# A change to a kernel

A Trainium2 kernel in raw Bass. Each change is traced through the code before it is run; then its result is given, and at the end why.

## The inputs

From the reference program:

~~~python
D_MODEL = 1024
BATCH = 1
SEQ = 512
DEPTH = 2
MIX_A = 512
MLSTM_HEADS = 4
MLSTM_DH = MIX_A // MLSTM_HEADS
MLSTM_CHUNK = 128
CONV_K = 4
MIX_B = D_MODEL - MIX_A
S5_GROUP = 16
S5_GROUPS = MIX_B // S5_GROUP
S5_STATE = 64
DT_MIN = 1e-3
DT_MAX = 1e-1
IN_A = 4 * MIX_A + 2 * MLSTM_HEADS + MIX_B
NSA_HEADS = 16
NSA_KV = 4
NSA_DH = D_MODEL // NSA_HEADS
KV_W = NSA_KV * NSA_DH
CMP_BLOCK = 32
CMP_STRIDE = 16
CMP_HIDDEN = 256
SEL_BLOCK = 64
SEL_TOPK = 16
WINDOW = 512
NSA_QBLOCK = 32
IN_C = D_MODEL + 6 * KV_W + 3 * NSA_HEADS
FORCE = 1e9
REL_BUCKETS = 32
REL_MAX_DIST = 128
MOE_GROUPS = 4
MOE_PER_GROUP = 4
MOE_EXPERTS = MOE_GROUPS * MOE_PER_GROUP
MOE_HIDDEN = 256
MOE_TOPK = 2
N_EVEN = (DEPTH + 1) // 2
N_ODD = DEPTH // 2
EPS = 1e-6
NEG = -1e30
kernel_name = 'hybrid_mlstm_s5_nsa_hmoe'
~~~

The reference program's inputs, by name, type and shape:

~~~text
x: float32 [1, 512, 1024]
c: float32 [1, 1024]
rel_bias: float32 [32, 16]
ada_w: float32 [2, 2, 1024, 3072]
ada_b: float32 [2, 2, 3072]
norm_g: float32 [2, 2, 1024]
final_g: float32 [1024]
a_w_in: float32 [1, 1024, 2568]
a_conv: float32 [1, 4, 1024]
a_b_i: float32 [1, 4]
a_b_f: float32 [1, 4]
a_head_g: float32 [1, 512]
s5_lam_re: float32 [1, 32, 64]
s5_lam_im: float32 [1, 32, 64]
s5_log_dt: float32 [1, 32]
s5_b_re: float32 [1, 32, 64, 16]
s5_b_im: float32 [1, 32, 64, 16]
s5_c_re: float32 [1, 32, 16, 64]
s5_c_im: float32 [1, 32, 16, 64]
s5_d: float32 [1, 32, 16]
s5_glu_w: float32 [1, 32, 16, 16]
s5_glu_b: float32 [1, 32, 16]
a_w_out: float32 [1, 1024, 1024]
n_w_in: float32 [1, 1024, 2608]
n_b_gate: float32 [1, 48]
n_cmp_pos: float32 [1, 2, 32, 64]
n_cmp_w1: float32 [1, 2, 2048, 256]
n_cmp_b1: float32 [1, 2, 256]
n_cmp_w2: float32 [1, 2, 256, 64]
n_cmp_b2: float32 [1, 2, 64]
n_w_out: float32 [1, 1024, 1024]
r_grp_w: float32 [2, 1024, 4]
r_grp_b: float32 [2, 4]
r_exp_w: float32 [2, 1024, 4, 4]
r_exp_b: float32 [2, 4, 4]
e_w_gate: float32 [2, 16, 1024, 256]
e_w_up: float32 [2, 16, 1024, 256]
e_w_down: float32 [2, 16, 256, 1024]
~~~

## The kernel

This version passes the check below. Parts that the changes do not touch are left out, as marked.

~~~python
from contextlib import ExitStack
import numpy as np
import concourse.bass as bass
from concourse import mybir
F32 = mybir.dt.float32
U32 = mybir.dt.uint32
ALU = mybir.AluOpType
ACT = mybir.ActivationFunctionType
AX = mybir.AxisListType
P = 128
T = 512
D = 1024
KD = D // P
# ... lines 14 to 16 left out
G5, S5P, S5C = 32, 64, 16
TAU = 8
NCH = T // TAU
NPW = TAU + 1
NH, NKV, R, DH = 16, 4, 4, 64
# ... lines 22 to 26 left out
EPS = 1e-6
# ... lines 28 to 33 left out
PB = 128
CC = 256
PI = float(np.pi)
C1 = 6.28125
# ... lines 38 to 45 stand in the diff
for _h in range(MH):
    STAGES += [("ml_h", 1 + NT + 2)] + [(f"ada1_{_h + 1}", 1)]
# ... lines 48 to 67 left out
for _n, (_, _i, _b) in enumerate(STEPS):
# ... lines 69 to 87 left out
def expert_chunks(l):
    out = []
# ... lines 90 to 96 stand in the diff
          + expert_chunks(0) + [("nin", 0, 0), ("nin", 0, 1)]
          + [x for c in range(8) for x in (("ada", 3, c), ("nin", 0, c + 2))]
# ... lines 99 to 101 left out
PLACE, LAST = {}, {}
# ... lines 103 to 122 left out
def dims(ap, *free, off=0):
    return bass.AP(tensor=ap.tensor, offset=ap.offset + off, ap=[list(ap.ap[0])] + [list(f) for f in free])
def build(nc, a, onehot, out):
# ... lines 126 to 128 left out
    with ExitStack() as ctx:
# ... lines 130 to 135 left out
        xT = sb("xT", [P, KD, T])
        hT = sb("hT", [P, KD, T])
        mixT = sb("mixT", [P, KD, T])
        arena = sb("arena", [P, 27136])
        ident = sb("ident", [P, P])
        ones = sb("ones", [P, P])
        par = sb("par", [P, 128 + 96])
        mod = sb("mod", [P, 4, 24])
        amul = sb("amul", [P, KD])
        sil = sb("sil", [P, KD])
        rstd = sb("rstd", [P, T])
        small = sb("small", [P, 96])
        def region(start, shape, parts=P, of=arena):
            n = int(np.prod(shape))
            ap = of[0:parts, start:start + n]
            if len(shape) == 1:
                return ap
            letters = "abcde"[:len(shape)]
            return ap.rearrange(f"p ({' '.join(letters)}) -> p {' '.join(letters)}",
                                **{x: s for x, s in zip(letters[1:], shape[1:])})
        Mt = region(0, [G5, P])
        ET = region(4096, [G5, P])
        Vaug = region(4096, [NT, MH, 129])
        F9 = region(8192, [G5, NPW, S5C])
        twc = region(12800, [G5, NCH])
        tws = region(14848, [G5, NCH])
        hmx = region(12800, [NT, MH, P])
        uk = region(16896, [G5, TAU, S5C])
        uk2 = region(16896, [TAU, MA], parts=NCH)
        Gk = region(16896, [G5, P], parts=16)
        ea = region(16896, [G5, NCH])
        za = region(18944, [G5, NCH])
# ... lines 168 to 170 left out
        Ba = region(20992, [G5, S5C])
        Bb = region(21504, [G5, S5C])
        Ca = region(22016, [G5, S5C])
        Cb = region(22528, [G5, S5C])
        Bba = region(23040, [G5, S5C])
        Bbb = region(23552, [G5, S5C])
        pc = region(24064, [G5, NPW])
        ps = region(24352, [G5, NPW])
        pt = region(24640, [G5, NPW])
        crow = region(25088, [2, 4, P])
        lrow = region(26112, [2, P], parts=32)
        s5s = region(26368, [16, G5])
        Ea = region(0, [G5, TAU, S5C], of=mixT[:, :, :].rearrange("p a b -> p (a b)"))
        so = region(0, [NT, MA], of=mixT[:, :, :].rearrange("p a b -> p (a b)"))
        F9f = region(8192, [G5, NPW * S5C])
# ... lines 186 to 214 left out
        Pw = region(20488, [4, T])
# ... lines 216 to 221 stand in the diff
        w2k = region(24968, [2, P])
# ... lines 223 to 226 left out
        tab = region(6144, [NH], parts=33)
# ... lines 228 to 232 left out
        frs = region(4096, [1024], parts=NH)
        osb = region(8192, [NT, D])
        wif = sb("wif", [P, KD, 8])
        gluc = region(7184, [G5, S5C])
        blk = region(7696, [TAU])
        vecs = sb("vecs", [P, 8])
        d5 = sb("d5", [16, G5])
        glub = sb("glub", [P, G5])
# ... lines 241 to 244 left out
        ct1 = region(2 * (T + 3), [T], of=misc)
# ... lines 246 to 249 left out
        sgn = sb("sgn", [P, 1])
        tokn = sb("tokn", [P, NT])
        jj = sb("jj", [P, P])
# ... lines 253 to 255 left out
        wsem = [sem(f"chunk_in{i}") for i in range(NSLOT + NXS)]
# ... lines 257 to 263 stand in the diff
                 "qk_ready", "v_ready", "so_ready", "arg_ready", "dexp_ready", "w_ready", "hm_ready",
                 "mixh_ready", "mix_ready", "x_upd", "dve_chain", "act_chain", "pool_chain", "dbg_out",
# ... lines 266 to 271 left out
        S = {n: sem(n) for n in names}
        xg_in = [sem(f"xg_in{i}") for i in range(4)]
        def bank(stage, i=0):
            return banks[TILE[(stage, i)][0]]
        def wait_full(eng, stage, i=0):
            b, nth = TILE[(stage, i)]
            eng.wait_ge(full[b], nth + 1)
        def wait_bank(eng, stage, i=0):
            b, nth = TILE[(stage, i)]
            if nth:
                eng.wait_ge(free[b], nth)
        def wait_read(eng, stage, i=0):
            b, nth = TILE[(stage, i)]
            eng.wait_ge(free[b], nth + 1)
        def fsem(stage, i=0):
            return full[TILE[(stage, i)][0]]
        def rsem(stage, i=0):
            return free[TILE[(stage, i)][0]]
        block = ctx.enter_context(nc.Block())
        def chunk(kind, m, c):
            s = PLACE[(kind, m, c)][0]
            return ring[:, s, :, :] if s < NSLOT else xring[s - NSLOT]
        @block.sync
        def _(sp):
# ... lines 296 to 320 left out
            for kind, m, c in CHUNKS:
                s, count, former = PLACE[(kind, m, c)]
                if s >= NSLOT and (m, s) not in in_arena:
                    in_arena.add((m, s))
                    sp.wait_ge(S["x_upd"], KD * (2 * m + 1))
                if former:
                    k0, m0, c0 = former
                    if k0 == "cw":
                        sp.wait_ge(S["cw_used"], 2 * m0 + c0 + 1)
                    elif k0 == "ada" and m0 == 3:
                        sp.wait_ge(S["ada_sum"], 24 + c0 + 1)
                    elif k0 == "ada":
                        sp.wait_ge(ada_used, 12 * m0 + c0 + 1)
                    else:
                        wait_full(sp, *LAST_TILE[(k0, m0, c0)])
                dst = chunk(kind, m, c)
                w = src[kind](m, c)
                if kind == "ed":
                    dst = dst.rearrange("p k c -> p (k c)").rearrange("p (k c) -> p k c", c=D)
                w = w.rearrange("(p k) c -> p k c" if kind in ("eg", "eu") else "(k p) c -> p k c", p=P)
                sp.dma_start(dst, w).then_inc(wsem[s], 16)
            for t in range(NT):
                sp.wait_ge(S["out_ready"], 2 * t + 2)
                sp.dma_start(out[0, t * P:(t + 1) * P, :], osb[:, t, :]).then_inc(S["out_sem"], 16)
            sp.wait_ge(S["out_sem"], 16 * NT)
        def wait_chunk(eng, kind, m, c):
            s, count, _ = PLACE[(kind, m, c)]
            eng.wait_ge(wsem[s], 16 * count)
# ... lines 349 to 352 left out
        def _(pe):
            mm, tr = nc.tensor.matmul, nc.tensor.transpose
            pe.wait_ge(S["const_ready"], 1)
            pe.wait_ge(S["x_in"], 16 * NT)
# ... lines 357 to 361 left out
            wait_bank(pe, "param")
            pe.wait_ge(S["raw_in"], RAW_IN)
            b = bank("param")
            tr(b[:, 0:128], raw[:, 0, :], ident[:, :])
# ... lines 366 to 371 stand in the diff
                    last = tr(bank("ct", s)[:, t * P:(t + 1) * P], crow[:, s, t, :], ident[:, :])
                last.then_inc(fsem("ct", s), 1)
            for i in range(2):
                wait_bank(pe, "fvec", i)
                if i == 0:
# ... lines 377 to 428 stand in the diff
                    for t in range(NT):
# ... lines 430 to 434 left out
            def ch_proj(stage, kind, m, cs, first=0):
                for n, c in enumerate(cs):
                    wait_chunk(pe, kind, m, c)
                    for j in range(2):
                        i = first + 2 * n + j
                        wait_bank(pe, stage, i)
                        for k in range(KD):
                            last = mm(bank(stage, i)[:, :], chunk(kind, m, c)[:, k, j * P:(j + 1) * P], hT[:, k, :],
                                      start=(k == 0), stop=(k == KD - 1))
# ... lines 444 to 449 stand in the diff
                for q in range(4):
                    last = tr(bank("u2", i)[0:NCH, q * P:(q + 1) * P],
# ... lines 452 to 457 stand in the diff
                last = tr(bank("ut", g // 8)[:, (g % 8) * NCH:(g % 8 + 1) * NCH],
# ... lines 459 to 470 stand in the diff
                    wait_bank(pe, "s5_e1", g // 8)
                    pe.wait_ge(S["ug_ready"], 4)
                    pe.wait_ge(S["et_ready"], 8)
                last = mm(bank("s5_e1", g // 8)[:, (g % 8) * NCH:(g % 8 + 1) * NCH], ET[:, g, :], Ug[:, g, :],
                          start=True, stop=True)
                if g % 8 == 7:
                    last.then_inc(fsem("s5_e1", g // 8), 1)
            for i in range(4):
                wait_bank(pe, "s5_eb", i)
                pe.wait_ge(S["ea_ready"], i + 1)
                mm(bank("s5_eb", i)[:, :], perm[:, :], ea[:, 8 * i:8 * i + 8, :].rearrange("p a b -> p (a b)"),
                   start=True, stop=True).then_inc(fsem("s5_eb", i), 1)
# ... lines 483 to 511 left out
            for i in range(8):
                st, ii = ("s5_k", i) if i < 4 else ("s5_t", i - 4)
# ... lines 514 to 740 left out
            for n in range(NI + 3):
# ... lines 742 to 762 left out
                if n >= 3:
# ... lines 764 to 768 left out
                    if b == 0:
                        half = 128 * (hp % 2)
# ... lines 771 to 792 left out
        def _(act):
            AC = nc.scalar.activation
            cnt = [0]
            def link(ins):
                cnt[0] += 1
                ins.then_inc(S["act_chain"], 1)
                act.wait_ge(S["act_chain"], cnt[0])
# ... lines 800 to 807 left out
            act.wait_ge(S["const_ready"], 1)
            for s, r, ap in rows:
                d(raw[r:r + ap.shape[0], s, :], ap).then_inc(S["raw_in"], 16)
            for half in range(2):
# ... lines 812 to 860 stand in the diff
                AC(rstd[:, :], rstd[:, :], ACT.Sqrt).then_inc(S["sqrt_ready"], 1)
# ... lines 862 to 879 stand in the diff
            AC(grow[:, 2, :], grow[:, 2, :], ACT.Ln, bias=1.0).then_inc(S["act_gate"], 1)
            act.wait_ge(S["arg_ready"], 2)
            AC(grow[:, 1, :], grow[:, 1, :], ACT.Exp).then_inc(S["act_gate"], 1)
            def conv_tile(st, i, n):
                wait_full(act, st, i)
                if n >= 2:
                    act.wait_ge(S["conv_ready"], n - 1)
                AC(cpad[:, n % 2, 3:], bank(st, i)[:, :], ACT.Copy).then_inc(S["cpad_ready"], 1)
                act.wait_ge(S["cpad_ready"], n + 1)
                nc.scalar.nop().then_inc(rsem(st, i), 1)
            def conv_sig(n):
# ... lines 891 to 893 left out
                AC(ct1[:, :], qkT[:, n, :], ACT.Sigmoid).then_inc(S["sig_ready"], 1)
# ... lines 895 to 900 stand in the diff
                   ACT.Copy).then_inc(S["ea_ready"], 1)
                act.wait_ge(S["ea_ready"], i + 1)
                nc.scalar.nop().then_inc(rsem("s5_e1", i), 1)
            for n in range(4, 8):
                conv_tile("qk2", n - 4, n)
# ... lines 906 to 1079 left out
            for i in range(8):
                wait_full(act, "xo", i)
                AC(osb[:, i // 2, (i % 2) * T:(i % 2 + 1) * T], bank("xo", i)[:, :], ACT.Copy).then_inc(S["out_ready"], 1)
        @block.vector
        def _(dve):
            V = nc.vector
            cnt = [0]
            def link(ins):
                cnt[0] += 1
                ins.then_inc(S["dve_chain"], 1)
# ... lines 1090 to 1122 stand in the diff
                link(V.tensor_scalar(t, x, 1.0 / (2 * PI), MAGIC, ALU.mult, ALU.add))
                link(V.tensor_scalar(t, t, MAGIC, None, ALU.subtract))
                for part in (C1, C2, C3):
                    link(V.tensor_scalar(c, t, -part, None, ALU.mult))
                    link(V.tensor_tensor(x, x, c, ALU.add))
                link(V.tensor_scalar(x, x, 3.1415925, -3.1415925, ALU.min, ALU.max))
                link(V.tensor_scalar(c, x, -1.0, None, ALU.mult))
                link(V.tensor_tensor(c, x, c, ALU.max))
# ... lines 1131 to 1136 stand in the diff
            signal(S["dve_s5"])
            dve.wait_ge(S["act_s5"], 4)
# ... lines 1139 to 1155 left out
            link(V.tensor_tensor(t1, t1, t2, ALU.subtract))
# ... lines 1157 to 1168 stand in the diff
            bB = dims(Bbb[:, 0, :], [S5C, G5], [0, TAU], [1, S5C])
            t4 = Mt.rearrange("p g (t c) -> p g t c", t=TAU)
            link(V.tensor_tensor(Ea, pcr, bA, ALU.mult))
# ... lines 1172 to 1232 stand in the diff
            link(V.tensor_scalar(li, bank("gates", 0)[0:4, :], vecs[0:4, 0:1], None, ALU.add))
            signal(rsem("gates", 0))
            wait_full(dve, "gates", 1)
            link(V.tensor_scalar(lf, bank("gates", 1)[0:4, :], vecs[0:4, 1:2], None, ALU.add))
            signal(rsem("gates", 1))
# ... lines 1238 to 1243 stand in the diff
            link(V.tensor_tensor_scan(sc, nM, lf, 0.0, ALU.mult, ALU.add))
            link(V.tensor_tensor(A, li, sc, ALU.subtract))
# ... lines 1246 to 1270 left out
                link(V.tensor_tensor(f2(za[:, sl]), bank("s5_eb", i)[:, :], f2(tws[:, sl]), ALU.mult))
                signal(rsem("s5_eb", i))
# ... lines 1273 to 1291 left out
            dve.wait_ge(S["glu_in"], 16 * TAU)
            for i in range(4):
# ... lines 1294 to 1297 left out
                if i == 0:
                    ada_part(1, 0)
                wait_full(dve, "s5_glu", i)
# ... lines 1301 to 1307 stand in the diff
                sl = slice(8 * i, 8 * i + 8)
                link(V.tensor_tensor(f2(Ug[:, sl]), f2(za[:, sl]), f2(ea[:, sl]), ALU.mult))
                signal(S["ys_ready"])
            for i in range(8):
                st, ii = ("s5_k", i) if i < 4 else ("s5_t", i - 4)
                wait_full(dve, st, ii)
                link(V.tensor_copy(uk2[:, :, 64 * i:64 * i + 64].rearrange("p t (g c) -> p g t c", c=S5C),
                                   bank(st, ii)[0:NCH, :].rearrange("p (g t c) -> p g t c", t=TAU, c=S5C)))
                signal(rsem(st, ii))
# ... lines 1317 to 1655 left out
        def _(pool):
            G = nc.gpsimd
            cnt = [0]
            def link(ins):
                cnt[0] += 1
                ins.then_inc(S["pool_chain"], 1)
                pool.wait_ge(S["pool_chain"], cnt[0])
# ... lines 1663 to 1678 left out
            link(G.iota(tokn[:, :], pattern=[[P, NT]], base=-4096, channel_multiplier=1,
                        allow_small_or_imprecise_dtypes=True))
# ... lines 1681 to 1691 stand in the diff
            pool.wait_ge(S["st_ready"], 1)
# ... lines 1693 to 1700 left out
            pool.dma_start(headg[:, :], a["a_head_g"].rearrange("o g -> (o g)").partition_broadcast(P)).then_inc(S["headg_in"], 16)
# ... lines 1702 to 1747 left out
            pool.dma_start(b2v[:, :], a["n_cmp_b2"][0, 1].partition_broadcast(P)).then_inc(S["nsa_in"], 16)
            pool.dma_start(bng[:, :], a["n_b_gate"][0].partition_broadcast(P)).then_inc(S["nsa_in"], 16)
            pool.wait_ge(S["f_out"], 16)
            pool.wait_ge(S["x_upd"], 2 * KD)
            for p in range(0, P, REP):
                pool.dma_start(biasT[p:p + REP, :, :],
                               bass.AP(tensor=bias_d.tensor, offset=bias_d.offset + P - 1 - p,
                                       ap=[[1023, REP], [REP * 1024, NH], [1, T]])).then_inc(S["bias_in"], 16)
            ada_sums(3)
# ... lines 1757 to 1764 stand in the diff
    ratio = np.log(np.maximum(dist, 1).astype(np.float32) / np.float32(exact)) / np.float32(np.log(MAXD / exact))
# ... lines 1766 to 1768 left out
def kernel(**inputs):
# ... lines 1770 to 1778 left out
    onehot = nc.dram_tensor("in_onehot", [33, 1024], F32, kind="ExternalInput").ap()
# ... lines 1780 to 1783 left out
~~~

## The check

Each version is built for the chip and then run in the instruction-level simulator with its race detector on. The run must end, and the outputs must be finite and agree with the reference within bounds. A version can fail by a data race, a semaphore race, a deadlock, NaN or inf, wrong values, a read of memory that it has not written, or a refusal by the build. The simulator fills memory that was never written with NaN and refuses most reads of bytes that still belong to an earlier tile.

## Change 1, to the kernel above

~~~diff
--- before.py
+++ after.py
@@ -38,8 +38,9 @@
 C2 = float(np.float32(2 * np.pi - C1))
 C3 = float(2 * np.pi - C1 - C2)
 MAGIC = 12582912.0
-STAGES = [("x", KD), ("param", 1), ("ct", 2), ("fvec", 2), ("ada0", 1), ("s5_e", 8), ("s5_g", 8), ("norm0", 1),
-          ("u", 4), ("u2", 8), ("ut", 4), ("gates", 2), ("qk", 4), ("s5_e1", 4), ("s5_eb", 4), ("qk2", 4),
+STAGES = [("x", KD), ("param", 1), ("adap", 1), ("norm0", 1), ("adap", 1), ("ct", 2), ("fvec", 2), ("adap", 2), ("ada0", 1),
+          ("u", 4), ("adap", 2), ("ada0g", 1), ("gates", 2), ("s5_e", 8), ("u2", 8), ("s5_g", 8), ("ut", 4), ("qk", 4),
+          ("s5_e1", 4), ("s5_eb", 4), ("qk2", 4),
           ("s5_zb", 4), ("s5_y", 4), ("v", 8), ("ada1_0", 1), ("s5_glu", 4), ("o", 8), ("s5_k", 4), ("s5_t", 4),
           ("gcol", 1)]
 STAGES += [("ml_h", 4)]
@@ -90,7 +91,8 @@
     for e in range(NI2 + 1):
         out += [(w, l, e) for w in ("eg", "eu") if e < NI2] + [("ed", l, e - 1)] * (e > 0)
     return out
-CHUNKS = ([("ada", 0, c) for c in range(12)] + [("ain", 0, c) for c in (8, 9, 0, 1, 2, 3, 4, 5)]
+CHUNKS = ([("ada", 0, c) for c in range(8)] + [("ain", 0, 8), ("ain", 0, 9)] + [("ada", 0, c) for c in range(8, 12)]
+          + [("ain", 0, c) for c in (0, 1, 2, 3, 4, 5)]
           + [("ada", 1, 0), ("ada", 1, 1), ("ain", 0, 6), ("ain", 0, 7)] + [("ada", 1, c) for c in range(2, 12)]
           + [("aout", 0, 0), ("aout", 0, 1), ("ada", 2, 0), ("ada", 2, 1), ("aout", 0, 2), ("aout", 0, 3)]
           + [("ada", 2, c) for c in range(2, 12)]
@@ -216,6 +218,8 @@
         PTc = region(22536, [4, T])
         Pr = region(16384, [3, 2, T])
         PTr = region(19456, [3, 2, T])
+        arow = region(6160, [2, 2, CC])
+        silz = region(7184, [KD, 32])
         oh = region(5120, [1024], parts=33)
         chid = region(22536, [2, 2, NKV, 32])
         wng = region(24584, [KD, 48])
@@ -257,7 +261,7 @@
         ada_used = sem("ada_used")
         full = [sem(f"bank_full{i}") for i in range(8)]
         free = [sem(f"bank_free{i}") for i in range(8)]
-        names = ["x_in", "raw_in", "small_in", "const_ready", "x_ready", "par_ready", "sil_ready", "mod_ready",
+        names = ["x_in", "raw_in", "dt_in", "c_in", "small_in", "angle", "pool_s5", "twiddle", "rows_ready", "rows_used", "const_ready", "x_ready", "par_ready", "sil_ready", "mod_ready",
                  "pow_ready", "e_ready", "et_ready", "g_ready", "m_in", "sq_ready", "h_part", "h_ready",
                  "uk_ready", "ug_ready", "act_s5", "dve_s5", "ea_ready", "za_ready", "xs_ready", "y_ready",
                  "ys_ready", "glu_in", "glu_ready", "gates_ready", "gcol_ready", "cpad_ready", "conv_ready", "sig_ready",
@@ -366,6 +370,51 @@
             tr(b[:, 128:224], raw[0:96, 1, :], ident[0:96, 0:96])
             tr(b[:, 224:256], lrow[:, 0, :], ident[0:32, 0:32])
             tr(b[:, 256:288], lrow[:, 1, :], ident[0:32, 0:32]).then_inc(fsem("param"), 1)
+            def ada_rows(q):
+                wait_bank(pe, "adap", q)
+                pe.wait_ge(S["sil_ready"], 1)
+                b = bank("adap", q)
+                for c in (2 * q, 2 * q + 1):
+                    wait_chunk(pe, "ada", 0, c)
+                    o = CC * (c % 2)
+                    for k in range(KD):
+                        g = k % 4
+                        last = mm(b[32 * g:32 * g + 32, o:o + CC], silz[:, k, :], chunk("ada", 0, c)[:, k, :],
+                                  start=(k < 4), stop=(k >= 4), skip_group_check=True)
+                    last.then_inc(ada_used, 1)
+                nc.tensor.nop().then_inc(fsem("adap", q), 1)
+            def ada_columns(q, stage):
+                if q in (0, 4):
+                    wait_bank(pe, stage)
+                pe.wait_ge(S["rows_ready"], q + 1)
+                for j in range(4):
+                    last = mm(bank(stage)[:, 4 * q + j:4 * q + j + 1], arow[:, q % 2, j // 2, P * (j % 2):P * (j % 2) + P],
+                              ones[:, 0:1], start=True, stop=True)
+                last.then_inc(S["rows_used"], 1)
+            def ada(m, chunks, stage, i=0):
+                wait_bank(pe, stage, i)
+                pe.wait_ge(S["sil_ready"], 1)
+                for c in chunks:
+                    w = chunk("ada", m, c)
+                    pe.wait_ge(S["ada_sum"], 12 * (m - 1) + c + 1)
+                    for j in range(2):
+                        last = mm(bank(stage, i)[:, 2 * c + j:2 * c + j + 1], w[:, 0, j * P:(j + 1) * P],
+                                  ones[:, 0:1], start=True, stop=True)
+                    last.then_inc(ada_used, 1)
+                mm(bank(stage, i)[:, 32:33], ones[:, :], sil[:, 0:1], start=True, stop=True).then_inc(fsem(stage, i), 1)
+            def ada_part(m, q):
+                ada(m, (2 * q, 2 * q + 1), f"ada{m}_{q}")
+            def norm(m):
+                wait_bank(pe, f"norm{m}")
+                b = bank(f"norm{m}")
+                for k in range(KD):
+                    pe.wait_ge(S["sq_ready"], KD * m + k + 1)
+                    last = mm(b[:, :], ones[:, :], hT[:, k, :], start=(k == 0), stop=(k == KD - 1))
+                last.then_inc(fsem(f"norm{m}"), 1)
+            ada_rows(0)
+            norm(0)
+            ada_rows(1)
+            pe.wait_ge(S["c_in"], 16 * 4)
             for s in range(2):
                 wait_bank(pe, "ct", s)
                 for t in range(4):
@@ -377,52 +426,13 @@
                     pe.wait_ge(S["oh_in"], 32)
                 mm(bank("fvec", i)[0:NH, :], tab[:, :], oh[:, T * i:T * i + T], start=True,
                    stop=True).then_inc(fsem("fvec", i), 1)
-            def ada(m, chunks, stage, i=0):
-                wait_bank(pe, stage, i)
-                pe.wait_ge(S["sil_ready"], 1)
-                for c in chunks:
-                    w = chunk("ada", m, c)
-                    if m:
-                        pe.wait_ge(S["ada_sum"], 12 * (m - 1) + c + 1)
-                        for j in range(2):
-                            last = mm(bank(stage, i)[:, 2 * c + j:2 * c + j + 1], w[:, 0, j * P:(j + 1) * P],
-                                      ones[:, 0:1], start=True, stop=True)
-                        last.then_inc(ada_used, 1)
-                        continue
-                    wait_chunk(pe, "ada", m, c)
-                    for j in range(2):
-                        for k in range(KD):
-                            last = mm(bank(stage, i)[:, 2 * c + j:2 * c + j + 1], w[:, k, j * P:(j + 1) * P],
-                                      sil[:, k:k + 1], start=(k == 0), stop=(k == KD - 1))
-                    last.then_inc(ada_used, 1)
-                mm(bank(stage, i)[:, 32:33], ones[:, :], sil[:, 0:1], start=True, stop=True).then_inc(fsem(stage, i), 1)
-            def ada_part(m, q):
-                ada(m, (2 * q, 2 * q + 1), f"ada{m}_{q}")
-            def norm(m):
-                wait_bank(pe, f"norm{m}")
-                b = bank(f"norm{m}")
-                for k in range(KD):
-                    pe.wait_ge(S["sq_ready"], KD * m + k + 1)
-                    last = mm(b[:, :], ones[:, :], hT[:, k, :], start=(k == 0), stop=(k == KD - 1))
-                last.then_inc(fsem(f"norm{m}"), 1)
-            ada(0, range(12), "ada0")
-            for g in range(G5):
-                if g % 4 == 0:
-                    wait_bank(pe, "s5_e", g // 4)
-                    pe.wait_ge(S["e_ready"], 1)
-                last = tr(bank("s5_e", g // 4)[:, (g % 4) * P:(g % 4 + 1) * P],
-                          Ea[:, g].rearrange("p a b -> p (a b)"), ident[:, :])
-                if g % 4 == 3:
-                    last.then_inc(fsem("s5_e", g // 4), 1)
-            for g in range(G5):
-                if g % 4 == 0:
-                    wait_bank(pe, "s5_g", g // 4)
-                    pe.wait_ge(S["pow_ready"], 1)
-                last = mm(bank("s5_g", g // 4)[0:16, (g % 4) * P:(g % 4 + 1) * P], Bba[:, g, :],
-                          F9f[:, g, 0:P], start=True, stop=True)
-                if g % 4 == 3:
-                    last.then_inc(fsem("s5_g", g // 4), 1)
-            norm(0)
+            ada_rows(2)
+            ada_columns(0, "ada0")
+            ada_columns(1, "ada0")
+            ada_rows(3)
+            ada_columns(2, "ada0")
+            ada_columns(3, "ada0")
+            nc.tensor.nop().then_inc(fsem("ada0"), 1)
             def tok_proj(stage, kind, m, cs, lhs, nwait=False):
                 for n, c in enumerate(cs):
                     wait_chunk(pe, kind, m, c)
@@ -444,6 +454,25 @@
                         last.then_inc(fsem(stage, i), 1)
             pe.wait_ge(S["h_ready"], KD)
             ch_proj("u", "ain", 0, (8, 9))
+            ada_rows(4)
+            ada_rows(5)
+            ada_columns(4, "ada0g")
+            ada_columns(5, "ada0g")
+            nc.tensor.nop().then_inc(fsem("ada0g"), 1)
+            for s in range(2):
+                wait_bank(pe, "gates", s)
+                for k in range(KD):
+                    last = mm(bank("gates", s)[0:4, :], wif[:, k, 4 * s:4 * s + 4], hT[:, k, :],
+                              start=(k == 0), stop=(k == KD - 1))
+                last.then_inc(fsem("gates", s), 1)
+            for g in range(G5):
+                if g % 4 == 0:
+                    wait_bank(pe, "s5_e", g // 4)
+                    pe.wait_ge(S["e_ready"], 1)
+                last = tr(bank("s5_e", g // 4)[:, (g % 4) * P:(g % 4 + 1) * P],
+                          Ea[:, g].rearrange("p a b -> p (a b)"), ident[:, :])
+                if g % 4 == 3:
+                    last.then_inc(fsem("s5_e", g // 4), 1)
             for i in range(8):
                 wait_bank(pe, "u2", i)
                 pe.wait_ge(S["ut_ready"], 4)
@@ -452,6 +481,14 @@
                               dims(Ug[:, 8 * (i // 2), :], [TAU, NCH], off=4 * (i % 2) + q), ident[:, :])
                 last.then_inc(fsem("u2", i), 1)
             for g in range(G5):
+                if g % 4 == 0:
+                    wait_bank(pe, "s5_g", g // 4)
+                    pe.wait_ge(S["pow_ready"], 1)
+                last = mm(bank("s5_g", g // 4)[0:16, (g % 4) * P:(g % 4 + 1) * P], Bba[:, g, :],
+                          F9f[:, g, 0:P], start=True, stop=True)
+                if g % 4 == 3:
+                    last.then_inc(fsem("s5_g", g // 4), 1)
+            for g in range(G5):
                 if g % 8 == 0:
                     wait_bank(pe, "ut", g // 8)
                     pe.wait_ge(S["uk_ready"], 8)
@@ -459,12 +496,6 @@
                           uk[0:NCH, g].rearrange("p a b -> p (a b)"), ident[0:NCH, 0:NCH])
                 if g % 8 == 7:
                     last.then_inc(fsem("ut", g // 8), 1)
-            for s in range(2):
-                wait_bank(pe, "gates", s)
-                for k in range(KD):
-                    last = mm(bank("gates", s)[0:4, :], wif[:, k, 4 * s:4 * s + 4], hT[:, k, :],
-                              start=(k == 0), stop=(k == KD - 1))
-                last.then_inc(fsem("gates", s), 1)
             ch_proj("qk", "ain", 0, (0, 1))
             for g in range(G5):
                 if g % 8 == 0:
@@ -812,49 +843,41 @@
                 d(raw[84:85, 1, 64 * half:64 * half + 64], a["n_cmp_b2"][0, 0:1, :]).then_inc(S["raw_in"], 16)
                 for s, key in enumerate(("s5_lam_re", "s5_lam_im")):
                     d(lrow[:, s, 64 * half:64 * half + 64], a[key][0]).then_inc(S["raw_in"], 16)
-                for s in range(2):
-                    key = ("s5_c_re", "s5_c_im")[(half + s) % 2]
-                    d(crow[:, s, :, 64 * half:64 * half + 64],
-                      a[key][0].rearrange("(t g) c p -> (g c) t p", g=8)).then_inc(S["raw_in"], 16)
-            assert RAW_IN == 16 * (7 + 2 * 5)
-            for half in range(2):
-                for s, dst in enumerate((Ba, Bb)):
-                    key = ("s5_b_re", "s5_b_im")[(half + s) % 2]
-                    d(dst[64 * half:64 * half + 64], a[key][0].rearrange("g p c -> p g c")).then_inc(S["small_in"], 16)
-            d(s5s[:, 0, :], a["s5_log_dt"].rearrange("o g -> (o g)").partition_broadcast(P)).then_inc(S["small_in"], 16)
-            d(wif[:, :, :], a["a_w_in"][0, :, 2048:2056].rearrange("(k p) c -> p k c", p=P)).then_inc(S["small_in"], 16)
-            d(d5[:, :], a["s5_d"][0].rearrange("g c -> c g"), allow_slow_non_contiguous=True).then_inc(S["small_in"], 16)
-            d(vecs[0:4, 0:1], a["a_b_i"].rearrange("o h -> h o")).then_inc(S["small_in"], 16)
-            d(vecs[0:4, 1:2], a["a_b_f"].rearrange("o h -> h o")).then_inc(S["small_in"], 16)
-            for tau in range(TAU):
-                d(glub[16 * tau:16 * tau + 16, :], a["s5_glu_b"][0].rearrange("g c -> c g"),
-                  allow_slow_non_contiguous=True).then_inc(S["small_in"], 16)
-            assert SMALL_IN == 16 * (4 + 5 + TAU)
+            assert RAW_IN == 16 * (7 + 2 * 3)
             for j in range(KD):
                 wait_full(act, "x", j)
                 AC(xT[:, j, :], bank("x", j)[:, :], ACT.Copy).then_inc(rsem("x", j), 1)
             nc.scalar.nop().then_inc(S["x_ready"], 1)
             act.wait_ge(S["par_ready"], 1)
             AC(small[:, 0:KD], par[:, PB:PB + 8], ACT.Sigmoid).then_inc(S["act_gate"], 1)
-            act.wait_ge(S["small_in"], SMALL_IN)
+            for k in range(KD):
+                wait_read(act, "x", k)
+                AC(hT[:, k, :], xT[:, k, :], ACT.Square).then_inc(S["sq_ready"], 1)
+            act.wait_ge(S["dt_in"], 16)
             AC(s5s[:, 1, :], s5s[:, 0, :], ACT.Exp).then_inc(S["act_s5"], 1)
+            def ada_row(q):
+                wait_full(act, "adap", q)
+                if q >= 2:
+                    act.wait_ge(S["rows_used"], q - 1)
+                AC(arow[:, q % 2].rearrange("p a b -> p (a b)"), bank("adap", q)[:, :], ACT.Copy).then_inc(S["rows_ready"], 1)
+                act.wait_ge(S["rows_ready"], q + 1)
+                nc.scalar.nop().then_inc(rsem("adap", q), 1)
             act.wait_ge(S["dve_s5"], 1)
             AC(ps[:, :, :], pc[:, :, :], ACT.Exp).then_inc(S["act_s5"], 1)
+            ada_row(0)
+            act.wait_ge(S["var_ready"], 1)
+            AC(rstd[:, :], rstd[:, :], ACT.Sqrt).then_inc(S["sqrt_ready"], 1)
+            ada_row(1)
             act.wait_ge(S["dve_s5"], 2)
             AC(F9[:, :, :, 0], F9[:, :, :, 0], ACT.Sin).then_inc(S["act_s5"], 1)
             AC(F9[:, :, :, 1], F9[:, :, :, 1], ACT.Sin).then_inc(S["act_s5"], 1)
-            act.wait_ge(S["dve_s5"], 3)
-            AC(tws[:, :, :], tws[:, :, :], ACT.Sin).then_inc(S["act_s5"], 1)
-            AC(twc[:, :, :], twc[:, :, :], ACT.Sin).then_inc(S["act_s5"], 1)
-            act.wait_ge(S["f_out"], 16)
-            for i in range(8):
-                wait_full(act, "s5_e", i)
-                AC(ET[:, 4 * i:4 * i + 4, :].rearrange("p a b -> p (a b)"), bank("s5_e", i)[:, :],
-                   ACT.Copy).then_inc(rsem("s5_e", i), 1)
-            nc.scalar.nop().then_inc(S["et_ready"], 8)
+            ada_row(2)
+            ada_row(3)
+            for k in range(KD):
+                act.wait_ge(S["h_part"], k + 1)
+                AC(hT[:, k, :], hT[:, k, :], ACT.Identity, bias=mod[:, 0, k:k + 1]).then_inc(S["h_ready"], 1)
             def norm(m):
-                if m:
-                    act.wait_ge(S["x_upd"], KD * m)
+                act.wait_ge(S["x_upd"], KD * m)
                 for k in range(KD):
                     AC(hT[:, k, :], xT[:, k, :], ACT.Square).then_inc(S["sq_ready"], 1)
                 act.wait_ge(S["var_ready"], m + 1)
@@ -862,18 +885,32 @@
                 for k in range(KD if m < 4 else 0):
                     act.wait_ge(S["h_part"], KD * m + k + 1)
                     AC(hT[:, k, :], hT[:, k, :], ACT.Identity, bias=mod[:, m, k:k + 1]).then_inc(S["h_ready"], 1)
-            norm(0)
             for i in range(4):
                 wait_full(act, "u", i)
+                if i == 0:
+                    wait_full(act, "ct", 1)
+                    act.wait_ge(S["angle"], 2)
                 AC(Ug[:, 8 * i:8 * i + 8, :].rearrange("p a b -> p (a b)"), bank("u", i)[:, :],
                    ACT.Copy).then_inc(S["ut_ready"], 1)
                 act.wait_ge(S["ut_ready"], i + 1)
                 nc.scalar.nop().then_inc(rsem("u", i), 1)
+            ada_row(4)
+            ada_row(5)
+            act.wait_ge(S["f_out"], 16)
+            act.wait_ge(S["rows_used"], 6)
+            for i in range(8):
+                wait_full(act, "s5_e", i)
+                AC(ET[:, 4 * i:4 * i + 4, :].rearrange("p a b -> p (a b)"), bank("s5_e", i)[:, :],
+                   ACT.Copy).then_inc(rsem("s5_e", i), 1)
+            nc.scalar.nop().then_inc(S["et_ready"], 8)
             for i in range(4):
                 wait_full(act, "ut", i)
                 AC(Ug[:, 8 * i:8 * i + 8, :].rearrange("p a b -> p (a b)"), bank("ut", i)[:, :],
                    ACT.Copy).then_inc(rsem("ut", i), 1)
             nc.scalar.nop().then_inc(S["ug_ready"], 4)
+            act.wait_ge(S["twiddle"], 1)
+            AC(tws[:, :, :], tws[:, :, :], ACT.Sin).then_inc(S["act_s5"], 1)
+            AC(twc[:, :, :], twc[:, :, :], ACT.Sin).then_inc(S["act_s5"], 1)
             act.wait_ge(S["arg_ready"], 1)
             AC(grow[:, 2, :], grow[:, 2, :], ACT.Exp).then_inc(S["act_gate"], 1)
             act.wait_ge(S["act_gate"], 2)
@@ -895,6 +932,7 @@
             for n in range(4):
                 conv_tile("qk", n, n)
                 conv_sig(n)
+            act.wait_ge(S["m_in"], 16 * TAU)
             for i in range(4):
                 wait_full(act, "s5_e1", i)
                 AC(ea[:, 8 * i:8 * i + 8, :].rearrange("p a b -> p (a b)"), bank("s5_e1", i)[:, :],
@@ -1090,33 +1128,53 @@
                 dve.wait_ge(S["dve_chain"], cnt[0])
             def signal(s, n=1):
                 V.nop().then_inc(s, n)
+            def ada_out(m, lo, n, stage, i=0):
+                wait_full(dve, stage, i)
+                link(V.tensor_tensor(mod[:, m, lo:lo + n], bank(stage, i)[:, lo:lo + n], par[:, 24 * m + lo:24 * m + lo + n], ALU.add))
+                signal(rsem(stage, i))
+            def ada_part(m, q):
+                ada_out(m, 4 * q, 4, f"ada{m}_{q}")
+            def variance(m):
+                st = f"norm{m}"
+                wait_full(dve, st)
+                link(V.tensor_scalar(rstd[:, :], bank(st)[:, :], 1.0 / D, EPS, ALU.mult, ALU.add))
+                signal(rsem(st))
+                signal(S["var_ready"])
+            def normalize(m):
+                if m == 0:
+                    dve.wait_ge(S["x_ready"], 1)
+                if m == 0:
+                    ada_out(0, 0, 16, "ada0")
+                if m == 4:
+                    link(V.tensor_copy(amul[:, :], par[:, PB + 40:PB + 48]))
+                else:
+                    link(V.scalar_tensor_tensor(out=amul[:, :], in0=mod[:, m, 8:16], scalar=1.0,
+                                                in1=par[:, PB + 8 + 8 * m:PB + 16 + 8 * m], op0=ALU.add, op1=ALU.mult))
+                dve.wait_ge(S["sqrt_ready"], m + 1)
+                link(V.reciprocal(rstd[:, :], rstd[:, :]))
+                for k in range(KD):
+                    V.scalar_tensor_tensor(out=hT[:, k, :], in0=xT[:, k, :], scalar=amul[:, k:k + 1],
+                                           in1=rstd[:, :], op0=ALU.mult, op1=ALU.mult).then_inc(S["h_part"], 1)
+            def norm(m):
+                variance(m)
+                normalize(m)
             wait_full(dve, "param")
             link(V.tensor_copy(par[:, :], bank("param")[:, 0:224]))
             lre, lim = s5s[:, 2, :], s5s[:, 3, :]
             link(V.tensor_copy(s5s[:, 2:4, :].rearrange("p a b -> p (a b)"), bank("param")[:, 224:288]))
             V.nop().then_inc(rsem("param"), 1)
             signal(S["par_ready"])
-            wait_full(dve, "ct", 0)
-            dve.wait_ge(S["const_ready"], 1)
-            link(V.tensor_scalar(Ca.rearrange("p a b -> p (a b)"), bank("ct", 0)[:, :], sgn[:, 0:1], None, ALU.mult))
-            signal(rsem("ct", 0))
-            wait_full(dve, "ct", 1)
-            link(V.tensor_scalar(Cb.rearrange("p a b -> p (a b)"), bank("ct", 1)[:, :], -1.0, None, ALU.mult))
-            signal(rsem("ct", 1))
+            link(V.memset(silz.rearrange("p a b -> p (a b)"), 0.0))
             dve.wait_ge(S["act_gate"], 1)
+            link(V.tensor_tensor(silz[:, :, 0], small[:, 0:KD], par[:, PB:PB + 8], ALU.mult))
             link(V.tensor_tensor(sil[:, :], small[:, 0:KD], par[:, PB:PB + 8], ALU.mult))
             signal(S["sil_ready"])
-            for i in range(2):
-                wait_full(dve, "fvec", i)
-                link(V.tensor_copy(frs[:, T * (1 - i):T * (1 - i) + T], dims(bank("fvec", i)[0:NH, :], [-1, T], off=T - 1)))
-                signal(rsem("fvec", i))
-            signal(S["f_ready"])
-            dve.wait_ge(S["small_in"], SMALL_IN)
-            link(V.tensor_scalar(Bb[0:64].rearrange("p a b -> p (a b)"), Bb[0:64].rearrange("p a b -> p (a b)"), -1.0, None, ALU.mult))
+            dve.wait_ge(S["const_ready"], 1)
             dve.wait_ge(S["act_s5"], 1)
             are, ang = s5s[:, 4, :], s5s[:, 5, :]
             link(V.tensor_tensor(are, lre, s5s[:, 1, :], ALU.mult))
             link(V.tensor_tensor(ang, lim, s5s[:, 1, :], ALU.mult))
+            signal(S["angle"])
             def outer(o, x, n):
                 link(V.tensor_tensor(o, dims(x, [1, G5], [0, n]), dims(jj[:, :], [0, G5], [1, n]), ALU.mult))
             def reduce_angle(x, t, c):
@@ -1131,6 +1189,7 @@
                 link(V.tensor_scalar(c, c, -1.0, PI / 2, ALU.mult, ALU.add))
             outer(pc[:, :, :], are, NPW)
             signal(S["dve_s5"])
+            variance(0)
             sx, cx = F9[:, :, :, 0], F9[:, :, :, 1]
             outer(sx, ang, NPW)
             reduce_angle(sx, pt[:, :, :], cx)
@@ -1157,12 +1216,26 @@
             link(V.tensor_tensor(ki, t1, iv, ALU.mult))
             krb, kib = dims(kr, [1, G5], [0, S5C]), dims(ki, [1, G5], [0, S5C])
             tmp = Ea[:, :, 0, :]
+            dve.wait_ge(S["small_in"], SMALL_IN)
+            link(V.tensor_scalar(Bb[0:64].rearrange("p a b -> p (a b)"), Bb[0:64].rearrange("p a b -> p (a b)"), -1.0, None, ALU.mult))
             link(V.tensor_tensor(Bba, Ba, krb, ALU.mult))
             link(V.tensor_tensor(tmp, Bb, kib, ALU.mult))
             link(V.tensor_tensor(Bba, Bba, tmp, ALU.add))
             link(V.tensor_tensor(Bbb, Bb, krb, ALU.mult))
             link(V.tensor_tensor(tmp, Ba, kib, ALU.mult))
             link(V.tensor_tensor(Bbb, Bbb, tmp, ALU.subtract))
+            wait_full(dve, "ct", 0)
+            link(V.tensor_scalar(Ca.rearrange("p a b -> p (a b)"), bank("ct", 0)[:, :], sgn[:, 0:1], None, ALU.mult))
+            signal(rsem("ct", 0))
+            wait_full(dve, "ct", 1)
+            link(V.tensor_scalar(Cb.rearrange("p a b -> p (a b)"), bank("ct", 1)[:, :], -1.0, None, ALU.mult))
+            signal(rsem("ct", 1))
+            for i in range(2):
+                wait_full(dve, "fvec", i)
+                link(V.tensor_copy(frs[:, T * (1 - i):T * (1 - i) + T], dims(bank("fvec", i)[0:NH, :], [-1, T], off=T - 1)))
+                signal(rsem("fvec", i))
+            signal(S["f_ready"])
+            normalize(0)
             pcr = dims(pc[:, 0, :], [NPW, G5], [-1, TAU], [0, S5C], off=TAU - 1)
             psr = dims(ps[:, 0, :], [NPW, G5], [-1, TAU], [0, S5C], off=TAU - 1)
             bA = dims(Bba[:, 0, :], [S5C, G5], [0, TAU], [1, S5C])
@@ -1172,61 +1245,17 @@
             link(V.tensor_tensor(t4, psr, bB, ALU.mult))
             link(V.tensor_tensor(Ea, Ea, t4, ALU.add))
             signal(S["e_ready"])
-            cA = dims(Ca[:, 0, :], [S5C, G5], [0, NPW], [1, S5C])
-            cB = dims(Cb[:, 0, :], [S5C, G5], [0, NPW], [1, S5C])
-            pcf = dims(pc[:, 0, :], [NPW, G5], [1, NPW], [0, S5C])
-            psf = dims(ps[:, 0, :], [NPW, G5], [1, NPW], [0, S5C])
-            tf = region(12800, [G5, NPW, S5C])
-            link(V.tensor_tensor(F9, pcf, cA, ALU.mult))
-            link(V.tensor_tensor(tf, psf, cB, ALU.mult))
-            link(V.tensor_tensor(F9, F9, tf, ALU.add))
+            tf = region(0, [G5 // 2, NPW, S5C])
+            for g in (0, G5 // 2):
+                cA = dims(Ca[:, g, :], [S5C, G5 // 2], [0, NPW], [1, S5C])
+                cB = dims(Cb[:, g, :], [S5C, G5 // 2], [0, NPW], [1, S5C])
+                pcf = dims(pc[:, g, :], [NPW, G5 // 2], [1, NPW], [0, S5C])
+                psf = dims(ps[:, g, :], [NPW, G5 // 2], [1, NPW], [0, S5C])
+                link(V.tensor_tensor(F9[:, g:g + G5 // 2], pcf, cA, ALU.mult))
+                link(V.tensor_tensor(tf, psf, cB, ALU.mult))
+                link(V.tensor_tensor(F9[:, g:g + G5 // 2], F9[:, g:g + G5 // 2], tf, ALU.add))
             signal(S["pow_ready"])
-            link(V.tensor_scalar(ang, ang, float(TAU), None, ALU.mult))
-            outer(tws, ang, NCH)
-            reduce_angle(tws, za, twc)
-            signal(S["dve_s5"])
-            def ada_out(m, lo, n, stage, i=0):
-                wait_full(dve, stage, i)
-                link(V.tensor_tensor(mod[:, m, lo:lo + n], bank(stage, i)[:, lo:lo + n], par[:, 24 * m + lo:24 * m + lo + n], ALU.add))
-                signal(rsem(stage, i))
-            def ada_part(m, q):
-                ada_out(m, 4 * q, 4, f"ada{m}_{q}")
-            ada_out(0, 0, 24, "ada0")
-            link(V.memset(Mt, 0.0))
-            for i in range(8):
-                wait_full(dve, "s5_g", i)
-                link(V.tensor_copy(Gk[:, 4 * i:4 * i + 4, :].rearrange("p a b -> p (a b)"), bank("s5_g", i)[0:16, :]))
-                signal(rsem("s5_g", i))
-            dd = ct1[0:16, :].rearrange("p (g c) -> p g c", g=G5)
-            link(V.tensor_tensor(dd, dims(ident[0:16, :], [0, G5], [1, S5C]), dims(d5[:, :], [1, G5], [0, S5C]), ALU.mult))
-            link(V.tensor_tensor(Gk[:, :, 0:S5C], Gk[:, :, 0:S5C], dd, ALU.add))
-            signal(S["g_ready"])
-            def norm(m):
-                if m == 4:
-                    link(V.tensor_copy(amul[:, :], par[:, PB + 40:PB + 48]))
-                else:
-                    link(V.scalar_tensor_tensor(out=amul[:, :], in0=mod[:, m, 8:16], scalar=1.0,
-                                                in1=par[:, PB + 8 + 8 * m:PB + 16 + 8 * m], op0=ALU.add, op1=ALU.mult))
-                st = f"norm{m}"
-                wait_full(dve, st)
-                link(V.tensor_scalar(rstd[:, :], bank(st)[:, :], 1.0 / D, EPS, ALU.mult, ALU.add))
-                signal(rsem(st))
-                signal(S["var_ready"])
-                dve.wait_ge(S["sqrt_ready"], m + 1)
-                link(V.reciprocal(rstd[:, :], rstd[:, :]))
-                for k in range(KD):
-                    V.scalar_tensor_tensor(out=hT[:, k, :], in0=xT[:, k, :], scalar=amul[:, k:k + 1],
-                                           in1=rstd[:, :], op0=ALU.mult, op1=ALU.mult).then_inc(S["h_part"], 1)
-            dve.wait_ge(S["x_ready"], 1)
-            norm(0)
-            dve.wait_ge(S["m_in"], 16 * TAU)
-            for n in range(8):
-                wait_full(dve, "u2", n)
-                g0, q = 8 * (n // 2), 4 * (n % 2)
-                link(V.tensor_copy(uk[0:NCH, g0:g0 + 8, q:q + 4, :],
-                                   bank("u2", n)[0:NCH, :].rearrange("p (t g c) -> p g t c", t=4, c=S5C)))
-                signal(rsem("u2", n))
-                signal(S["uk_ready"])
+            ada_out(0, 16, 8, "ada0g")
             wait_full(dve, "gates", 0)
             li, lf, sc = (grow[:, i, :] for i in range(3))
             A, E5, nM = li, lf, rstd[0:MH, :]
@@ -1238,6 +1267,26 @@
             link(V.tensor_scalar(sc, lf, -1.0, None, ALU.mult))
             link(V.tensor_tensor(sc, lf, sc, ALU.min))
             signal(S["arg_ready"])
+            dve.wait_ge(S["pool_s5"], 1)
+            for n in range(8):
+                wait_full(dve, "u2", n)
+                g0, q = 8 * (n // 2), 4 * (n % 2)
+                link(V.tensor_copy(uk[0:NCH, g0:g0 + 8, q:q + 4, :],
+                                   bank("u2", n)[0:NCH, :].rearrange("p (t g c) -> p g t c", t=4, c=S5C)))
+                signal(rsem("u2", n))
+                signal(S["uk_ready"])
+            link(V.scalar_tensor_tensor(out=twc, in0=tws, scalar=-1.0, in1=tws, op0=ALU.mult, op1=ALU.max))
+            link(V.tensor_scalar(twc, twc, -1.0, PI / 2, ALU.mult, ALU.add))
+            signal(S["twiddle"])
+            wait_full(dve, "ut", 3)
+            for i in range(8):
+                wait_full(dve, "s5_g", i)
+                link(V.tensor_copy(Gk[:, 4 * i:4 * i + 4, :].rearrange("p a b -> p (a b)"), bank("s5_g", i)[0:16, :]))
+                signal(rsem("s5_g", i))
+            dd = ct1[0:16, :].rearrange("p (g c) -> p g c", g=G5)
+            link(V.tensor_tensor(dd, dims(ident[0:16, :], [0, G5], [1, S5C]), dims(d5[:, :], [1, G5], [0, S5C]), ALU.mult))
+            link(V.tensor_tensor(Gk[:, :, 0:S5C], Gk[:, :, 0:S5C], dd, ALU.add))
+            signal(S["g_ready"])
             dve.wait_ge(S["act_gate"], 3)
             link(V.scalar_tensor_tensor(out=lf, in0=lf, scalar=0.0, in1=sc, op0=ALU.min, op1=ALU.subtract))
             link(V.memset(nM, 1.0))
@@ -1301,7 +1350,7 @@
                 for g in range(8 * i, 8 * i + 8):
                     V.tensor_scalar(ea[:, g, :], bank("s5_glu", i)[:, (g % 8) * NCH:(g % 8 + 1) * NCH],
                                     glub[:, g:g + 1], None, ALU.add).then_inc(S["dve_s5"], 1)
-                dve.wait_ge(S["dve_s5"], 3 + 8 * i + 8)
+                dve.wait_ge(S["dve_s5"], 2 + 8 * i + 8)
                 signal(rsem("s5_glu", i))
                 signal(S["rs_ready"])
                 dve.wait_ge(S["act_s5"], 6 + i + 1)
@@ -1681,11 +1730,43 @@
             link(G.iota(jj[:, :], pattern=[[1, P]], base=0, channel_multiplier=0,
                         allow_small_or_imprecise_dtypes=True))
             G.nop().then_inc(S["const_ready"], 1)
+            d = pool.dma_start
+            d(s5s[:, 0, :], a["s5_log_dt"].rearrange("o g -> (o g)").partition_broadcast(P)).then_inc(S["dt_in"], 16)
+            for half in range(2):
+                for s in range(2):
+                    key = ("s5_c_re", "s5_c_im")[(half + s) % 2]
+                    d(crow[:, s, :, 64 * half:64 * half + 64],
+                      a[key][0].rearrange("(t g) c p -> (g c) t p", g=8)).then_inc(S["c_in"], 16)
+            for half in range(2):
+                for s, dst in enumerate((Ba, Bb)):
+                    key = ("s5_b_re", "s5_b_im")[(half + s) % 2]
+                    d(dst[64 * half:64 * half + 64], a[key][0].rearrange("g p c -> p g c")).then_inc(S["small_in"], 16)
             link(G.memset(tab[32:33, :], NEG))
-            pool.dma_start(tab[0:32, :], a["rel_bias"]).then_inc(S["oh_in"], 16)
-            pool.dma_start(oh[:, :], onehot).then_inc(S["oh_in"], 16)
+            d(tab[0:32, :], a["rel_bias"]).then_inc(S["oh_in"], 16)
+            d(oh[:, :], onehot).then_inc(S["oh_in"], 16)
+            d(wif[:, :, :], a["a_w_in"][0, :, 2048:2056].rearrange("(k p) c -> p k c", p=P)).then_inc(S["small_in"], 16)
+            d(d5[:, :], a["s5_d"][0].rearrange("g c -> c g"), allow_slow_non_contiguous=True).then_inc(S["small_in"], 16)
+            d(vecs[0:4, 0:1], a["a_b_i"].rearrange("o h -> h o")).then_inc(S["small_in"], 16)
+            d(vecs[0:4, 1:2], a["a_b_f"].rearrange("o h -> h o")).then_inc(S["small_in"], 16)
+            for tau in range(TAU):
+                d(glub[16 * tau:16 * tau + 16, :], a["s5_glu_b"][0].rearrange("g c -> c g"),
+                  allow_slow_non_contiguous=True).then_inc(S["small_in"], 16)
+            assert SMALL_IN == 16 * (4 + 4 + TAU)
+            pool.wait_ge(S["angle"], 1)
+            link(G.tensor_scalar(s5s[:, 13, :], s5s[:, 5, :], float(TAU), None, ALU.mult))
+            link(G.tensor_tensor(tws, dims(s5s[:, 13, :], [1, G5], [0, NCH]), dims(jj[:, :], [0, G5], [1, NCH]), ALU.mult))
+            G.nop().then_inc(S["angle"], 1)
+            link(G.tensor_scalar(za, tws, 1.0 / (2 * PI), MAGIC, ALU.mult, ALU.add))
+            link(G.tensor_scalar(za, za, MAGIC, None, ALU.subtract))
+            for part in (C1, C2, C3):
+                link(G.tensor_scalar(twc, za, -part, None, ALU.mult))
+                link(G.tensor_tensor(tws, tws, twc, ALU.add))
+            link(G.tensor_scalar(tws, tws, 3.1415925, -3.1415925, ALU.min, ALU.max))
+            G.nop().then_inc(S["pool_s5"], 1)
             pool.wait_ge(S["f_ready"], 1)
             pool.dma_start(bias_d, dims(frs[:, 0:1], [0, REP], [1, 1024])).then_inc(S["f_out"], 16)
+            pool.wait_ge(S["pow_ready"], 1)
+            link(G.memset(Mt.rearrange("p a b -> p (a b)"), 0.0))
             pool.wait_ge(S["g_ready"], 1)
             for tau in range(TAU):
                 pool.dma_start(Mt[16 * tau:16 * tau + 16, :, 16 * tau:P], Gk[:, :, 0:P - 16 * tau]).then_inc(S["m_in"], 16)
@@ -1757,8 +1838,8 @@
             wait_full(pool, "ao", NH // 2 - 1)
             gathers(1)
 NSA_IN = 16 * 6
-RAW_IN = 16 * 17
-SMALL_IN = 16 * 17
+RAW_IN = 16 * 13
+SMALL_IN = 16 * 16
 def bucket_rows():
     dist = np.arange(2 * T) - T
     exact = BUCKETS // 2
~~~

### Trace

1. The diff, hunk by hunk.
 - STAGES: `adap` x6 and `ada0g` are new. `s5_e`(8), `u2`(8), `s5_g`(8), `ut`(4) now stand in that order, after `gates`.
 - CHUNKS: `ain` 8 and 9 come ahead of `ada` 8..11.
 - Regions: `arow` at 6160 (1024 words) and `silz` at 7184 (256 words).
 - Names: `dt_in`, `c_in`, `angle`, `pool_s5`, `twiddle`, `rows_ready`, `rows_used`.
 - PE: `ada_rows` and `ada_columns` replace the m=0 branch of `ada`. norm(0), gates, `s5_e` and `s5_g` move.
 - ACT: DMAs leave, squares come early, `ada_row` is new, and ET copies and twiddle Sin move.
 - DVE: norm is split, `ct`/`fvec` reads move, `tf` goes to words 0..2303 for each half, and the `s5_g` reads follow a wait on `ut` 3.
 - The `dve_s5` base becomes 2.
 - Pool: loads, twiddle angles, memset of Mt.
 - Constants: RAW_IN and SMALL_IN.

2. Counts. RAW_IN is 16·13 and the assert gives 7+2·3 = 13. SMALL_IN is 16·16: 4 for Ba/Bb, 4 for wif, d5 and vecs, 8 for glub. `c_in` has four DMAs, and PE waits 64. `dve_s5` now has two signals before glu, since the third became `twiddle`, so base 2 agrees. `act_s5` still gets 1+1+2+2 = 6 before glu.

3. Column layout of the modulation. For q=0, chunks 0 and 1 fill columns 0..255 and 256..511 of an `adap` bank. Group g = k%4 writes partitions 32g..32g+31, with `start` for k<4, then k+4 accumulates. The bank × quadrant clearing that the Trainium skill's PSUM page describes touches only a finished chunk when c is odd. `silz` is zero except in column 0, so the rest of each quadrant is zero, and the product with `ones` sums four partial rows. Output column 4q+j matches the old 2c+j. For q=5, columns 20..23 land in `ada0g`, which `ada_out(0, 16, 8, ...)` reads. Arithmetic agrees.

4. Overlaps. `tab` ends at 6160, `arow` ends at 7184, `silz` ends at 7440; all lie inside ET (4096..8191). ET is written after `act.wait_ge(S["rows_used"], 6)`, and the sixth `rows_used` follows every `ada_rows` on PE. `f_out` covers frs and, through fvec, oh and tab. `tf` has 16·9·16 = 2304 words, inside Mt. Pool's memset of Mt waits for `pow_ready`, which follows the last `tf` read.

5. Row buffers. `ada_row(2)` waits `rows_used` ≥ 1, from `ada_columns(0)`, which needs `rows_ready` ≥ 1. `ada_row(3)` waits 2, `ada_row(4)` waits 3, `ada_row(5)` waits 4; PE produces columns 0..3 before rows 4 and 5. No cycle there.

6. Does the end of `ada_rows` signal completion? `last.then_inc(ada_used, 1)` is followed by `nc.tensor.nop().then_inc(fsem("adap", q), 1)` with no wait. The old `ada` ended with a small matmul carrying that increment. The Trainium skill's PSUM page says an increment on a trailing nop can fire while the matmul is in flight. ACT then copies the bank. The same holds for `ada0` and `ada0g`. This is a possible race; whether the simulator counts it depends on how it treats this nop.

7. The start of the DVE chain: `angle` 1 comes from DVE. Pool waits for it and adds the second, and ACT waits 2 before writing Ug. DVE reaches `act_s5` 4 after two Exp and two Sin; ACT gets there after `ada_row(0)`, `var_ready` and `ada_row(1)`, all of which PE and DVE supply. `ct` and `fvec` banks are freed before `normalize(0)`. Within normalize, `ada0` needs columns 0..3, available once the PE passes fvec and `ada_rows(3)`. The chain closes, subject to the unprinted TILE map.

8. Moved `s5_g` reads. PE program order is now: `u2` 0..7, then `s5_g` 0..7, then `ut` 0..3. Each `s5_g` tile begins with `wait_bank(pe, "s5_g", g // 4)` and each `ut` tile with `wait_bank(pe, "ut", g // 8)`. On DVE the order is: eight `u2` copies, `twiddle`, `wait_full(dve, "ut", 3)`, and only then the loop that copies Gk and does `signal(rsem("s5_g", i))`. Question: can `ut` 3 be filled while no `s5_g` tile is freed?

9. Counting banks: `full` and `free` have eight entries each. `wait_bank` demands `free[b] >= nth`, that is, every earlier tenant of the bank has been read. With no `s5_g` tile freed, `s5_g` 0..7 must hold eight different banks, all eight. If the unprinted TILE map rotates, `ut` 0 takes the bank of `s5_g` 0. With any other map, two of the twelve tiles `s5_g` 0..7 and `ut` 0..3 still share a bank, and the later one waits for the earlier `s5_g` or `ut` tile to be read.

10. Can a `free` increment come from elsewhere? `rsem("s5_g", i)` appears only in the DVE loop. The `ut` reads on ACT free `ut` tiles, but cover the shortage only if all `ut` tiles used banks outside `s5_g`, and `s5_g` already occupies eight. Could several `s5_g` tiles share a bank? The second would wait for the first's read, which stands behind the same `wait_full`. PE therefore stops at or before `wait_bank` for `ut` 0.

11. The old order for comparison: DVE read `s5_g` 0..7 before any `u2` or `ut` wait, so the banks came back. The new wait protects `uk`, which shares words 16896 onward with Gk, from being overwritten before `ut` transposes it. Its purpose is real, but it closes the loop: PE waits for `free` of an `s5_g` bank, and DVE waits for `full` of `ut` 3. ACT waits for `ut` 0 and Pool for `g_ready`; neither can break it.

12. Ranking. The cycle is certain on every schedule and under every bank map with eight banks. The nop increments of step 6 come earlier in the run, but whether they are reported is uncertain. The forecast is a run that stops with PE at the `ut` bank wait and DVE at the `ut` 3 full wait, with a data race on an `adap` bank as the alternative.

Verdict before the run: it deadlocks (chance of passing: 3 in 100).

### Result

The version failed with a data race.

~~~text
PsumBankConflict: PSUM bank conflict (core 0): Activation READ(bank1) and the earlier PE WRITE(bank1) both use PSUM bank 1, partitions 0-31, and nothing orders them: the earlier instruction is PE instruction #49 and engine Activation is only synchronized with PE instructions through #36.
Prior Instruction I-756 :  PE Matmult out=[dt.float32@bank1_set+256:[[512, 32], [1, 256]]] in=[dt.float32@ring_set+3072:[[8192, 128], [1, 256]], dt.float32@arena_set+7312:[[27136, 128], [1, 32]]] start_tensor_calc=False stop_tensor_calc=True tile_size=(128, 32) tile_position=(0, 0) 
Current Instruction I-6651 : ACT Activation wait:S[bank_full1]>=2 out=[dt.float32@arena_set+6160:[[27136, 128], [1, 512]]] in=[dt.float32@bank1_set:[[512, 128], [1, 512]], 0, 1, 0] func=ActivationFunctionType.Copy  update:S[rows_ready]++1
~~~

## Trying a fix

Step 6 found this: the nop raising `bank_full1` leaves Activation I-6651 synchronized with PE only through #36, while I-756, PE #49, writes bank 1. The `ada0` and `ada0g` nops need the same wait. Steps 8 to 11 give a separate cycle, mended by putting `ut` before `s5_g`.

~~~diff
--- before.py
+++ after.py
@@ -40,5 +40,5 @@
 MAGIC = 12582912.0
 STAGES = [("x", KD), ("param", 1), ("adap", 1), ("norm0", 1), ("adap", 1), ("ct", 2), ("fvec", 2), ("adap", 2), ("ada0", 1),
-          ("u", 4), ("adap", 2), ("ada0g", 1), ("gates", 2), ("s5_e", 8), ("u2", 8), ("s5_g", 8), ("ut", 4), ("qk", 4),
+          ("u", 4), ("adap", 2), ("ada0g", 1), ("gates", 2), ("s5_e", 8), ("u2", 8), ("ut", 4), ("s5_g", 8), ("qk", 4),
           ("s5_e1", 4), ("s5_eb", 4), ("qk2", 4),
           ("s5_zb", 4), ("s5_y", 4), ("v", 8), ("ada1_0", 1), ("s5_glu", 4), ("o", 8), ("s5_k", 4), ("s5_t", 4),
@@ -383,4 +383,5 @@
                                   start=(k < 4), stop=(k >= 4), skip_group_check=True)
                     last.then_inc(ada_used, 1)
+                pe.wait_ge(ada_used, 2 * q + 2)
                 nc.tensor.nop().then_inc(fsem("adap", q), 1)
             def ada_columns(q, stage):
@@ -433,4 +434,5 @@
             ada_columns(2, "ada0")
             ada_columns(3, "ada0")
+            pe.wait_ge(S["rows_used"], 4)
             nc.tensor.nop().then_inc(fsem("ada0"), 1)
             def tok_proj(stage, kind, m, cs, lhs, nwait=False):
@@ -459,4 +461,5 @@
             ada_columns(4, "ada0g")
             ada_columns(5, "ada0g")
+            pe.wait_ge(S["rows_used"], 6)
             nc.tensor.nop().then_inc(fsem("ada0g"), 1)
             for s in range(2):
@@ -482,4 +485,12 @@
                 last.then_inc(fsem("u2", i), 1)
             for g in range(G5):
+                if g % 8 == 0:
+                    wait_bank(pe, "ut", g // 8)
+                    pe.wait_ge(S["uk_ready"], 8)
+                last = tr(bank("ut", g // 8)[:, (g % 8) * NCH:(g % 8 + 1) * NCH],
+                          uk[0:NCH, g].rearrange("p a b -> p (a b)"), ident[0:NCH, 0:NCH])
+                if g % 8 == 7:
+                    last.then_inc(fsem("ut", g // 8), 1)
+            for g in range(G5):
                 if g % 4 == 0:
                     wait_bank(pe, "s5_g", g // 4)
@@ -489,12 +500,4 @@
                 if g % 4 == 3:
                     last.then_inc(fsem("s5_g", g // 4), 1)
-            for g in range(G5):
-                if g % 8 == 0:
-                    wait_bank(pe, "ut", g // 8)
-                    pe.wait_ge(S["uk_ready"], 8)
-                last = tr(bank("ut", g // 8)[:, (g % 8) * NCH:(g % 8 + 1) * NCH],
-                          uk[0:NCH, g].rearrange("p a b -> p (a b)"), ident[0:NCH, 0:NCH])
-                if g % 8 == 7:
-                    last.then_inc(fsem("ut", g // 8), 1)
             ch_proj("qk", "ain", 0, (0, 1))
             for g in range(G5):
~~~

Each nop now follows a wait on counts that PE's own matmuls raise: `ada_used` 2q+2, `rows_used` 4 and 6. With `ut` ahead of `s5_g`, DVE's wait for `ut` 3 needs only `u2` reads, and ACT frees the `ut` banks. The two stages still take twelve tiles, so later banks likely keep their numbers. Unprinted uses of the regions or of row 13 of `s5s` remain the risk. Chance of passing: 72 in 100.

The patched version passed the check.

The pass confirms that the patched order satisfies the check, the patched version not having been run on a chip. The patch cures the race: PE waits for its own matmuls before each nop, so it issues nothing further until they complete. It also gives up issuing `s5_g` ahead of `ut`. No run tested the reordering alone, so the cycle remains an argument from the code. No other TensorE nop is printed.

## Why change 1 failed

The Trainium skill's PSUM page decides the case: the sequencer waits only for earlier instructions to be dispatched, so a trailing nop's increment is no completion signal. Before the change the increment sat on `ada`'s closing matmul, and matmuls complete in program order.

A chip is exposed too (not run). By the same page, a same-bank, same-quadrant overlap raises `PSUM_COLLISION` and can return wrong data.

The trace in hindsight. Step 6 found the exact fault but left it as "a possible race", and step 12 ranked it below the deadlock. What was assumed is that the checker might count the nop as completion. The PSUM page it cited says the opposite. The printed code puts a completion wait before many of its nops: `act.wait_ge(S["rows_ready"], q + 1)` stands before the nop that frees an `adap` bank, and on DVE the wait inside `link` stands before signals such as `signal(rsem("gates", 0))`. Not every nop has one: `nc.scalar.nop().then_inc(S["x_ready"], 1)` directly follows the copies.

`ada_row(0)` runs long before any `ut` tile, so the race is met first.

The cycle of steps 8 to 11 holds on the printed lines, but no run shows it. Twelve tiles over eight banks, with `wait_full(dve, "ut", 3)` ahead of every `s5_g` release, would stop PE. The patched version does not have it: STAGES and the PE code both place `ut` before `s5_g`. The counts in steps 2 to 5 recount correctly.

To carry over. When a change moves a PSUM bank's full increment from the last matmul to a trailing TensorE nop, and PE does not wait for that matmul's completion before the nop, treat the bank as unsignalled. Rank that race by where its first reader stands, ahead of a deadlock later in the run.
